# A change to a kernel

A Trainium2 kernel in raw Bass. Each change is traced through the code before it is run; then its result is given, and at the end why.

## The inputs

From the reference program:

~~~python
D_MODEL = 1024
BATCH = 1
SEQ = 512
DEPTH = 1
CHUNK = 64
CONV_K = 4
GDN_HEADS = 8
GDN_DK = 128
GDN_DV = 128
SSD_INNER = D_MODEL
SSD_HEADDIM = 64
SSD_HEADS = SSD_INNER // SSD_HEADDIM
SSD_GROUPS = 4
SSD_HPG = SSD_HEADS // SSD_GROUPS
SSD_STATE = 128
RET_HEADS = 4
RET_DK = 128
RET_DV = 256
ROPE_BASE = 10000.0
N_BRANCH = 3
MEM_LEN = 256
XA_HEADS = 4
XA_DH = D_MODEL // XA_HEADS
N_EXPERTS = 16
N_EXPERT_GROUPS = 4
EXPERTS_PER_GROUP = N_EXPERTS // N_EXPERT_GROUPS
TOP_K = 2
D_EXPERT = 512
MOE_BLOCK = 128
DN_ALPHA = (2 * DEPTH) ** 0.25
DN_BETA = (8 * DEPTH) ** -0.25
LN_EPS = 1e-5
RMS_EPS = 1e-6
GDN_QKV = 2 * GDN_HEADS * GDN_DK + GDN_HEADS * GDN_DV
SSD_XBC = SSD_INNER + 2 * SSD_GROUPS * SSD_STATE
SPLIT_SIZES = (GDN_QKV, GDN_HEADS * GDN_DV, GDN_HEADS, GDN_HEADS,
               SSD_XBC, SSD_INNER, SSD_HEADS,
               RET_HEADS * RET_DK, RET_HEADS * RET_DK, RET_HEADS * RET_DV, RET_HEADS * RET_DV,
               N_BRANCH * D_MODEL)
~~~

The reference program's inputs, by name, type and shape:

~~~text
x: float32 [1, 512, 1024]
mem: float32 [1, 256, 1024]
mix_w_in: float32 [1, 1024, 13344]
gdn_conv_w: float32 [1, 4, 3072]
gdn_a_log: float32 [1, 8]
gdn_dt_bias: float32 [1, 8]
gdn_norm_w: float32 [1, 128]
ssd_conv_w: float32 [1, 4, 2048]
ssd_conv_b: float32 [1, 2048]
ssd_a_log: float32 [1, 16]
ssd_dt_bias: float32 [1, 16]
ssd_d: float32 [1, 16]
ssd_norm_w: float32 [1, 1024]
w_proj_gdn: float32 [1, 1024, 1024]
w_proj_ssd: float32 [1, 1024, 1024]
w_proj_ret: float32 [1, 1024, 1024]
mix_w_out: float32 [1, 1024, 1024]
ln_mix_g: float32 [1, 1024]
ln_mix_b: float32 [1, 1024]
xa_w_q: float32 [1, 1024, 1024]
xa_w_k: float32 [1, 1024, 1024]
xa_w_v: float32 [1, 1024, 1024]
xa_w_o: float32 [1, 1024, 1024]
ln_xa_g: float32 [1, 1024]
ln_xa_b: float32 [1, 1024]
router_w: float32 [1024, 16]
router_b: float32 [16]
moe_w_gate: float32 [1, 16, 1024, 512]
moe_w_up: float32 [1, 16, 1024, 512]
moe_w_down: float32 [1, 16, 512, 1024]
ln_moe_g: float32 [1, 1024]
ln_moe_b: float32 [1, 1024]
~~~

## The kernel

This version passes the check below. Parts that the changes do not touch are left out, as marked.

~~~python
import concourse.bass as bass
from concourse import mybir
from contextlib import ExitStack
import numpy as np
D = 1024
S = 512
P = 128
KT = D // P
NT = S // P
GH = 8
SG, SR = 4, 4
SH = SG * SR
# ... lines 13 to 64 left out
class Count:
    def __init__(self, eng, sem, per, turn=0, base=0):
        self.eng, self.sem, self.n, self.per, self.turn, self.base = eng, sem, 0, per, turn, base
    def __call__(self, ins):
        self.n += 1
        ins.then_inc(self.sem, 1)
        self.eng.wait_ge(self.sem, self.turn * self.per + (self.base + self.n))
    def done(self):
        assert self.n == self.per, (self.n, self.per)
def program(nc, t, out, x2_dram, y_dram):
# ... lines 75 to 78 left out
    with ctx:
# ... lines 80 to 145 left out
        class Products:
# ... lines 147 to 186 left out
            def split_hi(self, act, j, i, hi):
                act.wait_ge(w_loaded[j], (i + (self.us[j] + 1)) * 16)
                nc.scalar.activation(hi[j % len(hi)], ring[:, j], ACT.Copy).then_inc(hi_ready[j % 2], 1)
            def split_lo(self, eng, unit, j, i, hi):
                eng.wait_ge(hi_ready[j % 2], self.split_count(j, i))
                unit.tensor_tensor(ringlo[:, j], ring[:, j], hi[j % len(hi)].bitcast(f32), ALU.subtract).then_inc(lo_ready[j % 2], 1)
# ... lines 193 to 350 left out
        end_phase()
        with ExitStack() as c2:
            def b2(name, shape, dt=f32):
                return c2.enter_context(nc.sbuf_tensor("r_" + name, shape, dt))
            t1, t2 = b2("t1", [P, 2, 4, 64]), b2("t2", [P, 2, 4, 64])
            qk = b2("qk", [P, NT, 2, P])
            qr, kr = qk[:, :, 0, :], qk[:, :, 1, :]
            qd, kd = b2("qd", [P, NT, P]), b2("kd", [P, NT, P])
            hi6 = b2("hi", [P, 6, KT, P], f32r)
            hi = [hi6[:, j] for j in range(6)]
            kT, qT, qdT, M = [b2(n_, [P, S]) for n_ in ("kT", "qT", "qdT", "M")]
            v = b2("v", [P, NT, 2, P])
            gh, gt, sg = b2("gh", [P, 2, S]), b2("gt", [P, 2, S]), b2("sg", [P, 2, S])
            St = b2("St", [P, 3, 2 * P])
            bn, mv = b2("bn", [P, NT, 6]), b2("mv", [P, NT, 2])
            var, rs = b2("var", [P, NT]), b2("rs", [P, NT])
            on = b2("on", [P, NT, 2, P])
            names = ("rot rot_done kd_done tokT_psum tokT_done score_psum m_done v_done gh_done gt_done sg_done kv_psum state o_psum "
                     "stat stat_all rs_in rs_out on_ready oT_psum y_done").split()
            q_ = {n_: sem("r_" + n_) for n_ in names}
            g = ret_g
            with nc.Block() as block:
                @block.sync
                def _(sp_):
                    in_turns(sp_, RH, lambda i, more: [g.load_next(sp_, j, i) for j in range(6)] if more else None)
                    for j in range(6):
                        g.wait_used(sp_, j, RH - 1)
                        ssd_g.load_first(sp_, j)
                @block.tensor
                def _(pe):
                    def body(i, more):
                        for half in range(2):
                            g.pair_tokens3(pe, 2, half, i, hi6[:, 2:4], xsplit, xlo)
                        pe.wait_ge(q_["y_done"], i * 2)
                        for j, src in enumerate((kr, qr, qd)):
                            pe.wait_ge(q_["rot_done"], i * 5 + (4, 4, 5)[j])
                            for n in range(NT):
                                ins = nc.tensor.transpose(psum[2 + j][:, n * P:(n + 1) * P], src[:, n, :], ident)
                            ins.then_inc(q_["tokT_psum"], 1)
                        pe.wait_ge(q_["tokT_done"], i * 3 + 3)
                        for n in range(NT):
                            c = slice(n * P, (n + 1) * P)
                            ins = nc.tensor.matmul(psum[2][:, c], kT[:, c], qT[:, c], start=True, stop=True)
                        ins.then_inc(q_["score_psum"], 1)
                        g.features3(pe, 4, i, hi, xsplit, xlo)
                        pe.wait_ge(q_["v_done"], i * 2 + 2)
                        pe.wait_ge(q_["kd_done"], i + 1)
                        for n in range(NT - 1):
                            bank, c0 = psum[3 + n // 2], (n % 2) * 256
                            ins = nc.tensor.matmul(bank[:, c0:c0 + 256], kd[:, n, :], v[:, n].rearrange("p a c -> p (a c)"), start=True, stop=True)
                        ins.then_inc(q_["kv_psum"], 1)
                        g.features3(pe, 5, i, hi, xsplit, xlo)
                        pe.wait_ge(q_["m_done"], i + 1)
                        pe.wait_ge(q_["state"], i * 3 + 3)
                        for n in range(NT):
                            c = slice(n * P, (n + 1) * P)
                            bank, c0 = psum[6 + n // 2], (n % 2) * 256
                            if n:
                                nc.tensor.matmul(bank[:, c0:c0 + 256], qdT[:, c], St[:, n - 1, :], start=True, stop=False)
                            ins = nc.tensor.matmul(bank[:, c0:c0 + 256], M[:, c], v[:, n].rearrange("p a c -> p (a c)"), start=(n == 0), stop=True)
                        ins.then_inc(q_["o_psum"], 1)
                        if more:
                            for half in range(2):
                                g.pair_tokens3(pe, 0, half, i + 1, hi6[:, 0:2], xsplit, xlo)
                        pe.wait_ge(q_["on_ready"], i + 1)
                        for a in range(2):
                            for n in range(NT):
                                ins = nc.tensor.transpose(psum[3 + a][:, n * P:(n + 1) * P], on[:, n, a, :], ident)
                            ins.then_inc(q_["oT_psum"], 1)
                    for half in range(2):
                        g.pair_tokens3(pe, 0, half, 0, hi6[:, 0:2], xsplit, xlo)
                    in_turns(pe, RH, body)
                @block.scalar
                def _(act):
                    def body(i, more):
# ... lines 426 to 433 stand in the diff
                            g.wait_read(act, 2 + a, i)
                            act.sem_inc(q_["v_done"], 1)
                        if more:
                            for j in range(2):
                                g.split_hi(act, j, i + 1, hi)
                        for a in range(2):
                            g.wait_ready(act, 4 + a, i)
                            if a == 0:
                                act.wait_ge(q_["y_done"], i * 2)
# ... lines 443 to 461 stand in the diff
                    cos, sin = [cst[:, c:c + NT * 64].rearrange("p (n c) -> p n c", n=NT) for c in (K_COS, K_SIN)]
                    def rotate(b, i):
                        g.wait_ready(dve, b, i)
                        n = slice(2 * b, 2 * b + 2)
                        ps = psum[b][:, :].rearrange("p (n a c) -> p n a c", n=2, a=4)
                        for tmp, table, done in ((t1, cos, q_["rot"]), (t2, sin, g_free[b])):
                            nc.vector.tensor_tensor(tmp[:, :, :, :], ps, table[:, n].unsqueeze(2).to_broadcast([P, 2, 4, 64]), ALU.mult).then_inc(done, 1)
                        g.wait_read(dve, b, i)
                        dve.wait_ge(q_["rot"], i * 2 + (b + 1))
                        a1, a2 = [x_[:, :, :, :].rearrange("p n (j a) c -> p n j a c", j=2) for x_ in (t1, t2)]
                        nc.vector.tensor_tensor(qk[:, n, :, 0:64], a1[:, :, :, 0, :], a2[:, :, :, 1, :], ALU.subtract).then_inc(q_["rot_done"], 1)
                        nc.vector.tensor_tensor(qk[:, n, :, 64:128], a1[:, :, :, 1, :], a2[:, :, :, 0, :], ALU.add).then_inc(q_["rot_done"], 1)
                        dve.wait_ge(q_["rot_done"], i * 5 + (2 * b + 2))
                    def decayed(i):
                        nc.vector.tensor_scalar(qd[:, :, :], qr, cst[:, ds(i + K_RCUM, 1)], None, ALU.mult).then_inc(q_["rot_done"], 1)
                        nc.vector.tensor_scalar(kd[:, :, :], kr, cst[:, ds(i + K_RKW, 1)], P ** -0.5, ALU.mult, ALU.mult).then_inc(q_["kd_done"], 1)
                    def body(i, more):
                        dve.wait_ge(q_["score_psum"], i + 1)
                        nc.vector.tensor_tensor(v3(M[:, :]), v3(psum[2][:, :]), cst[:, ds(i * P + K_RDEC, P)].unsqueeze(1).to_broadcast([P, NT, P]),
                                                ALU.mult).then_inc(q_["m_done"], 1)
                        dve.wait_ge(q_["kv_psum"], i + 1)
                        for n in range(NT - 1):
                            kv = psum[3 + n // 2][:, (n % 2) * 256:(n % 2) * 256 + 256]
                            if n == 0:
                                nc.vector.tensor_copy(St[:, 0, :], kv).then_inc(q_["state"], 1)
                            else:
                                dve.wait_ge(q_["state"], i * 3 + n)
                                nc.vector.scalar_tensor_tensor(out=St[:, n, :], in0=St[:, n - 1, :], scalar=cst[:, ds(i + K_RTOT, 1)], in1=kv,
                                                               op0=ALU.mult, op1=ALU.add).then_inc(q_["state"], 1)
                        for a in range(2):
                            g.wait_read(dve, 4 + a, i)
                            nc.vector.scalar_tensor_tensor(out=sg[:, a, :], in0=gt[:, a, :], scalar=1.0, in1=gh[:, a, :], op0=ALU.add, op1=ALU.mult).then_inc(q_["sg_done"], 1)
                        dve.wait_ge(q_["o_psum"], i + 1)
                        for n in range(NT):
                            nc.vector.bn_stats(bn[:, n, :], psum[6 + n // 2][:, (n % 2) * 256:(n % 2) * 256 + 256]).then_inc(q_["stat"], 1)
                        dve.wait_ge(q_["stat"], i * 8 + 4)
                        dve.sem_inc(q_["stat_all"], 1)
                        for n in range(NT):
                            nc.vector.bn_aggr(mv[:, n, :], bn[:, n, :]).then_inc(q_["stat"], 1)
                        dve.wait_ge(q_["stat"], i * 8 + 8)
                        nc.vector.tensor_scalar(var[:, :], mv[:, :, 1], LN_EPS, None, ALU.add).then_inc(q_["rs_in"], 1)
                        dve.wait_ge(q_["rs_out"], i + 1)
                        for n in range(NT):
                            ins = nc.vector.tensor_scalar(on[:, n].rearrange("p a c -> p (a c)"), psum[6 + n // 2][:, (n % 2) * 256:(n % 2) * 256 + 256],
                                                          mv[:, n, 0:1], rs[:, n:n + 1], ALU.subtract, ALU.mult)
                        ins.then_inc(q_["on_ready"], 1)
                        if more:
                            rotate(0, i + 1)
                            rotate(1, i + 1)
                            decayed(i + 1)
                        dve.wait_ge(q_["sg_done"], i * 2 + 2)
                        for a in range(2):
                            dve.wait_ge(q_["oT_psum"], i * 2 + (a + 1))
                            nc.vector.tensor_tensor(yT[:, 2, ds(i * 2 + a, 1), :].rearrange("p a c -> p (a c)"), psum[3 + a][:, :], sg[:, a, :], ALU.mult).then_inc(q_["y_done"], 1)
                    for j in range(4):
# ... lines 517 to 522 stand in the diff
        with ExitStack() as c2:
            def b2(name, shape, dt=f32):
                return c2.enter_context(nc.sbuf_tensor("s_" + name, shape, dt))
            acc, th, fm = b2("acc", [P, 4, S]), b2("th", [P, 4, S]), b2("fm", [P, 4, S])
            zh, zt = b2("zh", [P, NT, 2, P]), b2("zt", [P, NT, 2, P])
            sz = zt
            xs, bt = b2("xs", [P, NT, 2, P]), b2("bt", [P, NT, P])
            v, vk, y = b2("v", [P, NT, 256]), b2("vk", [P, NT, 256]), b2("y", [P, NT, 256])
            lla, dec = b2("lla", [P, SR, NT, P]), b2("dec", [P, SR, S])
            M = dec
            hi4 = b2("hi", [P, 4, KT, P], f32r)
            hi = [hi4[:, b] for b in (2, 3, 0, 1, 0, 1)]
            St, ts = b2("St", [P, 3, 256]), b2("ts", [P, 2, 256])
            yi = zh[:, 0:3].rearrange("p n a c -> p n (a c)")
            ssq, rs = b2("ssq", [P, NT]), b2("rs", [P, NT])
            names = ("conv_acc conv_th conv_fm fm_done cv zh_done zt_done sz_done tok_psum tok_done lla_ready dec_psum dec_ready score_psum m_done "
                     "v_done vk_done kv_psum st state y_psum yw sq_done rs_in rs_out on_ready oT_psum y_done").split()
            q_ = {n_: sem("s_" + n_) for n_ in names}
            g = ssd_g
            with nc.Block() as block:
                @block.sync
                def _(sp_):
                    in_turns(sp_, SG, lambda i, more: [g.load_next(sp_, j, i) for j in range(6)] if more else None)
                    for j in range(4):
                        g.wait_used(sp_, j, SG - 1)
                        gdn_g.load_first(sp_, j)
                @block.tensor
                def _(pe):
                    def decays(i, r):
                        pe.wait_ge(q_["lla_ready"], i * 4 + (r + 1))
                        if r >= 2:
                            pe.wait_ge(q_["dec_ready"], i * 4 + (r - 1))
                        b = psum[6 + r % 2]
                        for n in range(NT):
                            nc.tensor.matmul(b[:, n * P:(n + 1) * P], lla[:, r, n, :], cst[:, K_U:K_U + P], start=(n == 0), stop=False, skip_group_check=True)
                        nc.tensor.matmul(b[:, :], identb[:, :], negb[:, :, :].rearrange("p n c -> p (n c)"), start=False, stop=True,
                                         skip_group_check=True).then_inc(q_["dec_psum"], 1)
                    def body(i, more):
                        for j in range(3):
                            pe.wait_ge(q_["fm_done"], i * 4 + (j + 1))
                            for n in range(NT):
                                ins = nc.tensor.transpose(psum[2 + j][:, n * P:(n + 1) * P], fm[:, j, n * P:(n + 1) * P], ident)
                            ins.then_inc(q_["tok_psum"], 1)
                        pe.wait_ge(q_["yw"], i * 7)
                        decays(i, 0)
                        decays(i, 1)
                        g.pair_tokens3(pe, 4, 0, i, hi4[:, 0:2], xsplit, xlo)
                        pe.wait_ge(q_["fm_done"], i * 4 + 4)
                        for n in range(NT):
                            c = slice(n * P, (n + 1) * P)
                            ins = nc.tensor.matmul(psum[5][:, c], fm[:, 2, c], fm[:, 3, c], start=True, stop=True)
                        ins.then_inc(q_["score_psum"], 1)
                        decays(i, 2)
                        decays(i, 3)
                        pe.wait_ge(q_["tok_done"], i * 3 + 3)
                        pe.wait_ge(q_["vk_done"], i + 1)
                        for n in range(NT - 1):
                            bank, c0 = psum[2 + n // 2], (n % 2) * 256
                            ins = nc.tensor.matmul(bank[:, c0:c0 + 256], bt[:, n, :], vk[:, n, :], start=True, stop=True)
                        ins.then_inc(q_["kv_psum"], 1)
                        g.pair_tokens3(pe, 4, 1, i, hi4[:, 0:2], xsplit, xlo)
                        pe.wait_ge(q_["m_done"], i * 4 + 4)
                        for n in range(NT):
                            for r in range(SR):
                                c0 = (n % 2) * 256 + r * 64
                                ins = nc.tensor.matmul(psum[6 + n // 2][:, c0:c0 + 64], M[:, r, n * P:(n + 1) * P], v[:, n, r * 64:(r + 1) * 64], start=True, stop=True)
                        ins.then_inc(q_["y_psum"], 1)
                        pe.wait_ge(q_["state"], i * 3 + 3)
                        for n in range(1, NT):
                            c0 = (n % 2) * 256
                            ins = nc.tensor.matmul(psum[4 + n // 2][:, c0:c0 + 256], fm[:, 3, n * P:(n + 1) * P], St[:, n - 1, :], start=True, stop=True)
                        ins.then_inc(q_["y_psum"], 1)
                        if more:
                            for j in range(3):
                                g.features3(pe, j, i + 1, hi, xsplit, xlo)
                        pe.wait_ge(q_["on_ready"], i + 1)
                        for a in range(2):
                            for n in range(NT):
                                ins = nc.tensor.transpose(psum[2 + a][:, n * P:(n + 1) * P], vk[:, n, a * P:(a + 1) * P], ident)
                            ins.then_inc(q_["oT_psum"], 1)
                        if more:
                            for j in range(3, 4):
                                g.features3(pe, j, i + 1, hi, xsplit, xlo)
                        pe.wait_ge(q_["y_done"], i * 2 + 2)
                    for j in range(4):
                        g.features3(pe, j, 0, hi, xsplit, xlo)
                    in_turns(pe, SG, body)
                @block.scalar
                def _(act):
                    def conv(j, i):
# ... lines 613 to 618 stand in the diff
                        for j, dst in enumerate((xs[:, :, 0, :], xs[:, :, 1, :], bt[:, :, :])):
# ... lines 620 to 627 stand in the diff
                            for j in range(2):
                                g.split_hi(act, j, i + 1, hi)
                        for a in range(2):
                            g.wait_ready(act, 4 + a, i)
                            nc.scalar.activation(zh[:, 2 * a:2 * a + 2].rearrange("p n a c -> p (n a c)"), psum[a][:, :], ACT.Copy, scale=0.5).then_inc(q_["zh_done"], 1)
                            nc.scalar.activation(zt[:, 2 * a:2 * a + 2].rearrange("p n a c -> p (n a c)"), psum[a][:, :], ACT.Tanh, scale=0.5).then_inc(g_free[a], 1)
                        if more:
                            g.split_hi(act, 2, i + 1, hi)
                            g.split_hi(act, 3, i + 1, hi)
                            conv(0, i + 1)
                        act.wait_ge(q_["yw"], i * 7 + 7)
                        nc.scalar.activation(v[:, :, :], y[:, :, :], ACT.Square).then_inc(q_["sq_done"], 1)
                        if more:
                            conv(1, i + 1)
                        for a in range(2):
                            act.wait_ge(q_["oT_psum"], i * 2 + (a + 1))
                            nc.scalar.activation(yT[:, 1, ds(i * 2 + a, 1), :].rearrange("p a c -> p (a c)"), psum[2 + a][:, :], ACT.Copy,
                                                 scale=nw_s[:, ds(i * 2 + a, 1)]).then_inc(q_["y_done"], 1)
                        if more:
                            conv(2, i + 1)
                            conv(3, i + 1)
                    for j in range(4):
                        g.split_hi(act, j, 0, hi)
                    for j in range(4):
                        conv(j, 0)
                    in_turns(act, SG, body)
                @block.gpsimd
                def _(pool):
                    def log_decays(i):
                        for r in range(SR):
# ... lines 658 to 665 stand in the diff
                            pool.wait_ge(q_["dec_psum"], i * 4 + 4)
                            log_decays(i + 1)
                            for j in range(2, 4):
# ... lines 669 to 674 stand in the diff
                    return ap.unsqueeze(3).to_broadcast([P, ap.shape[1], 4, 64])
                def r4(ap):
                    return ap.rearrange("p n (r c) -> p n r c", r=4)
                @block.vector
                def _(dve):
                    def conv(j, i):
                        ch = (i * 2, i * 2 + 1, i + 8, i + 12)[j]
                        dve.wait_ge(q_["conv_acc"], i * 4 + (j + 1))
                        p = psum[j % 2]
                        for m in (1, 2):
                            nc.vector.scalar_tensor_tensor(out=acc[:, j, m:S], in0=p[:, 0:S - m], scalar=cw_s[:, 3 - m, ds(ch, 1)],
                                                           in1=acc[:, j, m:S], op0=ALU.mult, op1=ALU.add).then_inc(q_["conv_fm"], 1)
                            dve.wait_ge(q_["conv_fm"], i * 8 + (2 * j + m))
                        nc.vector.scalar_tensor_tensor(out=acc[:, j, 3:S], in0=p[:, 0:S - 3], scalar=cw_s[:, 0, ds(ch, 1)],
                                                       in1=acc[:, j, 3:S], op0=ALU.mult, op1=ALU.add).then_inc(g_free[j % 2], 1)
                    def silu(j, i):
                        dve.wait_ge(q_["conv_th"], i * 4 + (j + 1))
                        nc.vector.scalar_tensor_tensor(out=fm[:, j, :], in0=th[:, j, :], scalar=1.0, in1=acc[:, j, :], op0=ALU.add, op1=ALU.mult).then_inc(q_["fm_done"], 1)
                    def body(i, more):
                        link = Count(dve, q_["cv"], 5, i)
                        dve.wait_ge(q_["tok_done"], i * 3 + 3)
                        xs4 = xs[:, :, :, :].rearrange("p n a (b c) -> p n (a b) c", b=2)
                        nc.vector.tensor_tensor(r4(v[:, :, :]), xs4, heads(sp[:, :, ds(i * 4 + 8, 4)]), ALU.mult).then_inc(q_["v_done"], 1)
                        dve.wait_ge(q_["v_done"], i + 1)
                        nc.vector.tensor_tensor(r4(vk[:, :, :]), r4(v[:, :, :]), heads(ekw[:, :, ds(i * 4 + 8, 4)]), ALU.mult).then_inc(q_["vk_done"], 1)
                        dve.wait_ge(q_["score_psum"], i + 1)
                        for r in range(SR):
                            dve.wait_ge(q_["dec_ready"], i * 4 + (r + 1))
                            nc.vector.tensor_tensor(M[:, r, :], psum[5][:, :], dec[:, r, :], ALU.mult).then_inc(q_["m_done"], 1)
                        dve.wait_ge(q_["kv_psum"], i + 1)
                        for n in range(NT - 1):
                            kv = psum[2 + n // 2][:, (n % 2) * 256:(n % 2) * 256 + 256]
                            if n == 0:
                                nc.vector.tensor_copy(St[:, 0, :], kv).then_inc(q_["state"], 1)
                            else:
                                dve.wait_ge(q_["state"], i * 3 + n)
                                link(nc.vector.tensor_tensor(ts[:, n - 1, :].rearrange("p (r c) -> p r c", r=4), St[:, n - 1, :].rearrange("p (r c) -> p r c", r=4),
                                                             etot[:, n, ds(i * 4 + 8, 4)].unsqueeze(2).to_broadcast([P, 4, 64]), ALU.mult))
                                nc.vector.tensor_tensor(St[:, n, :], ts[:, n - 1, :], kv, ALU.add).then_inc(q_["state"], 1)
                        link(nc.vector.tensor_tensor(r4(y[:, :, :]), xs4, heads(par[:, ds(i * 4 + 48, 4)].unsqueeze(1).to_broadcast([P, NT, 4])), ALU.mult))
                        for a in range(2):
                            g.wait_read(dve, 4 + a, i)
                        link(nc.vector.scalar_tensor_tensor(out=sz[:, :, :, :].rearrange("p n a c -> p (n a c)"), in0=zt[:, :, :, :].rearrange("p n a c -> p (n a c)"),
                                                            scalar=1.0, in1=zh[:, :, :, :].rearrange("p n a c -> p (n a c)"), op0=ALU.add, op1=ALU.mult))
                        dve.wait_ge(q_["y_psum"], i * 2 + 2)
                        for b in range(2):
                            nc.vector.tensor_tensor(y[:, 2 * b:2 * b + 2, :].rearrange("p n c -> p (n c)"), y[:, 2 * b:2 * b + 2, :].rearrange("p n c -> p (n c)"),
                                                    psum[6 + b][:, :], ALU.add).then_inc(q_["yw"], 1)
                        for n in range(1, NT):
                            nc.vector.tensor_tensor(yi[:, n - 1, :].rearrange("p (r c) -> p r c", r=4), psum[4 + n // 2][:, (n % 2) * 256:(n % 2) * 256 + 256].rearrange("p (r c) -> p r c", r=4),
                                                    ecum[:, n, ds(i * 4 + 8, 4)].unsqueeze(2).to_broadcast([P, 4, 64]), ALU.mult).then_inc(q_["yw"], 1)
                        dve.wait_ge(q_["yw"], i * 7 + 5)
                        nc.vector.tensor_tensor(y[:, 1:NT, :], y[:, 1:NT, :], yi[:, :, :], ALU.add).then_inc(q_["yw"], 1)
                        dve.wait_ge(q_["yw"], i * 7 + 6)
                        nc.vector.tensor_tensor(y[:, :, :], y[:, :, :], sz[:, :, :, :].rearrange("p n a c -> p n (a c)"), ALU.mult).then_inc(q_["yw"], 1)
                        if more:
                            conv(0, i + 1)
                        dve.wait_ge(q_["sq_done"], i + 1)
                        link(nc.vector.tensor_reduce(ssq[:, :], v[:, :, :], AX.X, ALU.add))
                        nc.vector.tensor_scalar(ssq[:, :], ssq[:, :], 1.0 / 256, RMS_EPS, ALU.mult, ALU.add).then_inc(q_["rs_in"], 1)
                        if more:
                            silu(0, i + 1)
                        dve.wait_ge(q_["rs_out"], i + 1)
                        nc.vector.tensor_tensor(vk[:, :, :], y[:, :, :], rs[:, :].unsqueeze(2).to_broadcast([P, NT, 256]), ALU.mult).then_inc(q_["on_ready"], 1)
                        if more:
                            for j in range(1, 4):
                                conv(j, i + 1)
                                silu(j, i + 1)
                        link.done()
                    for j in range(4):
                        g.split_lo(dve, nc.vector, j, 0, hi)
# ... lines 746 to 751 stand in the diff
        end_phase()
        with ExitStack() as c2:
            def b2(name, shape, dt=f32):
                return c2.enter_context(nc.sbuf_tensor("g_" + name, shape, dt))
            acc, th = b2("acc", [P, 4, S]), b2("th", [P, 4, S])
            fm = b2("fm", [P, 4, S])
            sq = b2("sq", [P, 3, NT, P])
            ssq, rs = b2("ssq", [P, 12]), b2("rs", [P, 12])
            kn, kb, kbe, kd = [b2(n_, [P, NT, P]) for n_ in ("kn", "kb", "kbe", "kd")]
            qn, qd, vb = [b2(n_, [P, NT, P]) for n_ in ("qn", "qd", "vb")]
            knT, kbT, qnT, qdT = [b2(n_, [P, S]) for n_ in ("knT", "kbT", "qnT", "qdT")]
            lla, dec = b2("lla", [P, NT, P]), b2("dec", [P, S])
            AT, atT = b2("AT", [P, S]), b2("atT", [P, S])
            Cl = b2("Cl", [P, LEVELS - 1, S])
            T, TT, X = b2("T", [P, S]), b2("TT", [P, S]), b2("X", [P, S])
            nwT, vn = b2("nwT", [P, S]), b2("vn", [P, S])
            St = b2("St", [P, 3, P])
            on = b2("on", [P, S])
            names = ("conv_acc conv_th conv_fm fm_done tok_psum tok_norm rs_in rs_out tokT_psum tokT_done lla_ready dec_psum dec_ready "
                     "score_psum score_done cl_ready t0_psum lev_x_psum lev_x lev_y_psum lev_t wT_psum wT_ready vn_psum vn_ready kv_psum state "
                     "z_acc lev_tt x0 o_psum on_ready oT_psum y_done tok_sq g_dve g_lv").split()
            q_ = {n_: sem("g_" + n_) for n_ in names}
            g = gdn_g
            with nc.Block() as block:
                @block.sync
                def _(sp_):
                    in_turns(sp_, GH, lambda i, more: [g.load_next(sp_, j, i) for j in range(4)] if more else None)
                    for j in range(4):
                        g.wait_used(sp_, j, GH - 1)
                        mrg_g[0].load_first(sp_, j)
                @block.tensor
                def _(pe):
                    def four(dst, lhs, rhs):
                        for n in range(NT):
                            c = slice(n * P, (n + 1) * P)
                            ins = nc.tensor.matmul(dst[:, c], lhs[:, c], rhs[:, c], start=True, stop=True)
                        return ins
                    def turned(bank, src):
                        for n in range(NT):
                            ins = nc.tensor.transpose(bank[:, n * P:(n + 1) * P], src(n), ident)
                        return ins
                    def body(i, more):
                        def ahead(j, k0, k1):
                            if more:
                                g.features(pe, j, i + 1, xT, k0, k1)
                        for j in range(3):
                            if j == 2:
                                g.features(pe, 3, i, xT)
                            pe.wait_ge(q_["fm_done"], i * 4 + (j + 1))
                            turned(psum[2 + j], lambda n: fm[:, j, n * P:(n + 1) * P]).then_inc(q_["tok_psum"], 1)
                        pe.wait_ge(q_["lla_ready"], i + 1)
                        for n in range(NT):
                            nc.tensor.matmul(psum[5][:, n * P:(n + 1) * P], lla[:, n, :], cst[:, K_U:K_U + P], start=(n == 0), stop=False, skip_group_check=True)
                        nc.tensor.matmul(psum[5][:, :], identb[:, :], negb[:, :, :].rearrange("p n c -> p (n c)"), start=False, stop=True,
                                         skip_group_check=True).then_inc(q_["dec_psum"], 1)
                        pe.wait_ge(q_["on_ready"], i)
                        for j, src in enumerate((kn, kb, qn, qd)):
                            pe.wait_ge(q_["tok_norm"], i * 7 + (1, 2, 4, 5)[j])
                            turned(psum[(6, 7, 2, 3)[j]], lambda n: src[:, n, :]).then_inc(q_["tokT_psum"], 1)
                        ahead(0, 0, 2)
                        pe.wait_ge(q_["tokT_done"], i * 4 + 2)
                        four(psum[6], knT, kbT).then_inc(q_["score_psum"], 1)
                        ahead(0, 2, 3)
                        pe.wait_ge(q_["tokT_done"], i * 4 + 4)
                        four(psum[7], knT, qnT).then_inc(q_["score_psum"], 1)
                        ahead(0, 3, 6)
                        pe.wait_ge(q_["lev_tt"], i * 7 + 1)
                        turned(psum[4], lambda n: TT[:, n * P:(n + 1) * P]).then_inc(q_["t0_psum"], 1)
                        ahead(0, 6, 8)
                        for l in range(1, LEVELS):
                            pe.wait_ge(q_["cl_ready"], i * 6 + l)
                            pe.wait_ge(q_["lev_t"], i * 6 + l)
                            four(psum[5], Cl[:, l - 1], T).then_inc(q_["lev_x_psum"], 1)
                            ahead(1, l - 1, l)
                            pe.wait_ge(q_["lev_x"], i * 6 + l)
# ... lines 827 to 1023 left out
        with ExitStack() as c2:
# ... lines 1025 to 1040 left out
            with nc.Block() as block:
# ... lines 1042 to 1068 left out
                def _(act):
# ... lines 1070 to 1072 left out
                    mrg_g[0].split_hi(act, 0, 0, hi)
                    for k in range(KT):
                        nc.scalar.activation(xhi[:, k, :], xT[:, k, :], ACT.Copy).then_inc(q_["x_hi"], 1)
                    mrg_g[0].split_hi(act, 1, 0, hi)
                    for k in range(KT):
                        y_hi(0, k)
                    for b in range(3):
                        g = mrg_g[b]
                        def body(i, more):
                            for j in range(4):
# ... lines 1083 to 1086 left out
                                if nxt:
                                    nxt[0].split_hi(act, nxt[1], nxt[2], hi)
# ... lines 1089 to 1092 left out
                def _(dve):
# ... lines 1094 to 1101 left out
                    mrg_g[0].split_lo(dve, nc.vector, 0, 0, hi)
# ... lines 1103 to 1105 left out
                    mrg_g[0].split_lo(dve, nc.vector, 1, 0, hi)
                    for k in range(KT):
                        y_lo(0, k)
                    for b in range(3):
                        g = mrg_g[b]
                        def body(i, more):
                            for j in range(4):
# ... lines 1113 to 1123 left out
                                if nxt:
                                    nxt[0].split_lo(dve, nc.vector, nxt[1], nxt[2], hi)
# ... lines 1126 to 1151 left out
                v_hi, v_lo = [[sem(f"{tag}_w_{n_}{h}") for h in range(2)] for n_ in ("hi", "lo")]
# ... lines 1153 to 1244 left out
        with ExitStack() as c2:
# ... lines 1246 to 1258 left out
            with nc.Block() as block:
# ... lines 1260 to 1311 left out
                def _(act):
# ... lines 1313 to 1325 left out
                    def body(i, more):
# ... lines 1327 to 1330 left out
                        if more:
                            g.split_hi(act, 0, i + 1, hi)
                            g.split_hi(act, 1, i + 1, hi)
                        take(4, i)
                        take(5, i)
                        if more:
                            take(0, i + 1)
                            g.split_hi(act, 2, i + 1, hi)
# ... lines 1339 to 1341 left out
                        if more:
                            take(1, i + 1)
                            g.split_hi(act, 3, i + 1, hi)
# ... lines 1345 to 1350 left out
                    g.split_hi(act, 0, 0, hi)
                    g.split_hi(act, 1, 0, hi)
                    for j in range(4):
                        take(j, 0)
                        if j < 2:
                            g.split_hi(act, j + 2, 0, hi)
                    in_turns(act, XH, body)
                @block.vector
                def _(dve):
# ... lines 1360 to 1363 left out
                    def body(i, more):
# ... lines 1365 to 1373 left out
                        if more:
                            for j in range(4):
                                g.split_lo(dve, nc.vector, j, i + 1, hi)
                    for j in range(4):
                        g.split_lo(dve, nc.vector, j, 0, hi)
# ... lines 1379 to 1531 left out
        with ExitStack() as c2:
# ... lines 1533 to 1539 left out
            def expert_sems(tag):
                names = "turn idx xT_psum xT_hi xT_done gate_psum up_psum gt sg hid hT_psum hT_hi hT_done y_psum ye w_hi w_lo".split()
# ... lines 1542 to 1548 left out
            def split_hi(act, s, part, u, q):
                act.wait_ge(s[f"{parts_in[part]}{u}"], (q + 1) * 16)
                for c in range(CH):
                    nc.scalar.activation(chunk(whi[(1 - u, u, u)[part]], c), chunk(w[u][:, part], c), ACT.Copy).then_inc(s["w_hi"], 1)
            def split_lo(dve, s, part, u, first):
                for c in range(CH):
                    dve.wait_ge(s["w_hi"], first + (c + 1))
                    nc.vector.tensor_tensor(chunk(wlo[u][:, part], c), chunk(w[u][:, part], c), chunk(whi[(1 - u, u, u)[part]], c).bitcast(f32),
                                            ALU.subtract).then_inc(s["w_lo"], 1)
# ... lines 1558 to 1632 left out
            with nc.Block() as block:
                @block.sync
                def _(sp_):
# ... lines 1636 to 1641 left out
                    def rows_out(m, i, u):
                        sp_.wait_ge(main["ye"], m * 2 + 4)
                        sp_.sem_inc(main["turn"], 1)
                        sp_.dma_start(y_dram[ds(i * 256 + u * P, P), :], ye[:, u, :]).then_inc(main[f"stored{u}"], 16)
                    with sp_.Fori(0, NE // 2 - 1) as i:
                        for u in range(2):
                            m = i * 2 + u
                            sp_.wait_ge(main["gate_psum"], m + 1)
                            sp_.sem_inc(main["turn"], 1)
                            load_expert(sp_, w[u], i * 2 + (u + 2), 0, main[f"gate_in{u}"])
                            sp_.wait_ge(main["up_psum"], m + 1)
                            sp_.sem_inc(main["turn"], 1)
                            load_expert(sp_, w[u], i * 2 + (u + 2), 1, main[f"up_in{u}"])
                            sp_.wait_ge(main["y_psum"], m * 2 + 2)
                            sp_.sem_inc(main["turn"], 1)
# ... lines 1657 to 1663 left out
                    with sp_.Fori(0, NOV) as j:
                        with sp_.If(nov > j):
# ... lines 1666 to 1669 left out
                            sp_.sem_inc(over["turn"], 1)
                            sp_.dma_start(y_dram[ds(j * P + NE * P, P), :], ye[:, 0, :]).then_inc(over["stored0"], 16)
                            sp_.wait_ge(over["stored0"], (j + 2) * 16)
                            sp_.sem_inc(over["turn"], 1)
                @block.gpsimd
                def _(pool):
                    def gather(s, m, q, u, col):
                        nc.gpsimd.tensor_copy(idx[:, u:u + 1], col).then_inc(s["idx"], 1)
                        pool.wait_ge(s["idx"], m + 1)
                        pool.sem_inc(s["turn"], 1)
# ... lines 1680 to 1691 left out
                    with pool.Fori(0, NOV) as j:
                        with pool.If(nov > j):
# ... lines 1694 to 1696 left out
                            pool.sem_inc(over["turn"], 1)
# ... lines 1698 to 1721 left out
                def _(act):
                    def step(m, i, u, ahead):
                        if ahead:
                            act_rows(act, main, m + 1)
                            split_hi(act, main, 1, 1 - u, i + u)
# ... lines 1727 to 1730 left out
                        split_hi(act, main, 2, u, i)
                        if ahead == 2:
                            act.wait_ge(main["up_psum"], m + 2)
                            split_hi(act, main, 0, u, i + 1)
                    act_rows(act, main, 0)
                    for part in range(2):
                        split_hi(act, main, part, 0, 0)
                    act_gate(act, main, 0, 0)
                    act.wait_ge(main["up_psum"], 1)
                    split_hi(act, main, 0, 1, 0)
                    pairs(act, step)
                    nov = act.value_load(r_tab[0:1, 7:8], min_val=0, max_val=NOV)
                    with act.Fori(0, NOV) as j:
                        with act.If(nov > j):
                            act_rows(act, over, j)
                            for part in range(2):
                                split_hi(act, over, part, 0, j)
                            act_gate(act, over, j, 0)
                            act.wait_ge(over["up_psum"], j + 1)
                            split_hi(act, over, 2, 0, j)
                            act_hidden(act, over, j)
                @block.vector
                def _(dve):
                    def step(m, i, u, ahead):
                        first = before_step(m, ahead)
                        if ahead:
                            dve_rows(dve, main, m + 1)
                            split_lo(dve, main, 1, 1 - u, first)
                        dve_hT(dve, main, m)
                        split_lo(dve, main, 2, u, first + (CH if ahead else 0))
                        if ahead:
                            dve_hidden(dve, main, m + 1, 1 - u)
                        if ahead == 2:
                            split_lo(dve, main, 0, u, first + 2 * CH)
# ... lines 1765 to 1767 left out
                    for part in range(2):
                        split_lo(dve, main, part, 0, part * CH)
                    dve_hidden(dve, main, 0, 0)
                    split_lo(dve, main, 0, 1, 2 * CH)
# ... lines 1772 to 1776 left out
                    with dve.Fori(0, NOV) as j:
                        with dve.If(nov > j):
                            dve_rows(dve, over, j)
                            for part in range(2):
                                split_lo(dve, over, part, 0, j * 3 * CH + part * CH)
                            dve_hidden(dve, over, j, 0)
                            split_lo(dve, over, 2, 0, j * 3 * CH + 2 * CH)
# ... lines 1784 to 1858 left out
~~~

## The check

Each version is built for the chip and then run in the instruction-level simulator with its race detector on. The run must end, and the outputs must be finite and agree with the reference within bounds. A version can fail by a data race, a semaphore race, a deadlock, NaN or inf, wrong values, a read of memory that it has not written, or a refusal by the build. The simulator fills memory that was never written with NaN and refuses most reads of bytes that still belong to an earlier tile. The race detector takes semaphore waits and drains, with what follows from them, as order. Queue order serves between TensorE's matmuls and transposes, except in the row-tile case below; on another engine it does not order a compute instruction's write after an earlier compute instruction's read, whatever the distance. It also counts as data races, when nothing orders them, two engines on one PSUM bank and 32-partition quadrant, reads included; two matmuls from different row tiles of one tiling mode into one bank and quadrant; and two Pool instructions in which different Q7 cores both read or both write the same 16 partitions, the cores being counted from each operand's start partition. A wait on an engine's compute instruction covers its earlier compute instructions. Most reads of SBUF or PSUM bytes last written under another tensor's name are refused, padding included.

## Change 1, to the kernel above

~~~diff
--- before.py
+++ after.py
@@ -426,8 +426,6 @@
                         for j, (dst, sc) in enumerate(((kT, P ** -0.5), (qT, 1.0), (qdT, 1.0))):
                             act.wait_ge(q_["tokT_psum"], i * 3 + (j + 1))
                             nc.scalar.activation(dst[:, :], psum[2 + j][:, :], ACT.Copy, scale=sc).then_inc(q_["tokT_done"], 1)
-                        for j in range(4, 6):
-                            g.split_hi(act, j, i, hi)
                         for a in range(2):
                             g.wait_ready(act, 2 + a, i)
                             nc.scalar.activation(v[:, 2 * a:2 * a + 2].rearrange("p n a c -> p (n a c)"), psum[a][:, :], ACT.Copy).then_inc(g_free[a], 1)
@@ -443,19 +441,22 @@
                             nc.scalar.activation(gh[:, a, :], psum[a][:, :], ACT.Copy, scale=0.5).then_inc(q_["gh_done"], 1)
                             nc.scalar.activation(gt[:, a, :], psum[a][:, :], ACT.Tanh, scale=0.5).then_inc(g_free[a], 1)
                         if more:
-                            for j in range(2, 4):
+                            for j in range(2, 6):
                                 g.split_hi(act, j, i + 1, hi)
-                    for j in range(4):
+                    for j in range(6):
                         g.split_hi(act, j, 0, hi)
                     in_turns(act, RH, body)
                 @block.gpsimd
                 def _(pool):
                     def body(i, more):
-                        for j, turn in ((4, i), (5, i), (0, i + 1), (1, i + 1), (2, i + 1), (3, i + 1)):
-                            if more or j >= 4:
-                                g.split_lo(pool, nc.gpsimd, j, turn, hi)
+                        if more:
+                            for j in range(4):
+                                g.split_lo(pool, nc.gpsimd, j, i + 1, hi)
                         pool.wait_ge(q_["rs_in"], i + 1)
                         nc.gpsimd.tensor_tensor(rs[:, :], var[:, :], half[:, 0:NT], ALU.pow).then_inc(q_["rs_out"], 1)
+                        if more:
+                            for j in range(4, 6):
+                                g.split_lo(pool, nc.gpsimd, j, i + 1, hi)
                     in_turns(pool, RH, body)
                 @block.vector
                 def _(dve):
@@ -517,6 +518,8 @@
                         g.split_lo(dve, nc.vector, j, 0, hi)
                     rotate(0, 0)
                     rotate(1, 0)
+                    for j in range(4, 6):
+                        g.split_lo(dve, nc.vector, j, 0, hi)
                     decayed(0)
                     in_turns(dve, RH, body)
         end_phase()
@@ -613,6 +616,8 @@
                         ch = (i * 2, i * 2 + 1, i + 8, i + 12)[j]
                         g.wait_ready(act, j, i)
                         nc.scalar.activation(acc[:, j, :], psum[j % 2][:, :], ACT.Identity, scale=cw_s[:, 3, ds(ch, 1)], bias=cb_s[:, ds(ch, 1)]).then_inc(q_["conv_acc"], 1)
+                        if j >= 2:
+                            g.split_hi(act, j + 2, i, hi)
                         g.wait_read(act, j, i)
                         nc.scalar.activation(th[:, j, :], acc[:, j, :], ACT.Tanh).then_inc(q_["conv_th"], 1)
                     def body(i, more):
@@ -620,8 +625,6 @@
                             act.wait_ge(q_["tok_psum"], i * 3 + (j + 1))
                             nc.scalar.activation(dst, v3(psum[2 + j][:, :]), ACT.Copy).then_inc(q_["tok_done"], 1)
                         for r in range(SR):
-                            if r < 2:
-                                g.split_hi(act, 4 + r, i, hi)
                             act.wait_ge(q_["dec_psum"], i * 4 + (r + 1))
                             nc.scalar.activation(dec[:, r, :], psum[6 + r % 2][:, :], ACT.Exp).then_inc(q_["dec_ready"], 1)
                         if more:
@@ -658,8 +661,6 @@
                             nc.gpsimd.tensor_tensor(lla[:, r], cst[:, K_L:K_L + P].unsqueeze(1).to_broadcast([P, NT, P]),
                                                     la[:, :, ds(i * 4 + (8 + r), 1)].to_broadcast([P, NT, P]), ALU.mult).then_inc(q_["lla_ready"], 1)
                     def body(i, more):
-                        for j in (4, 5):
-                            g.split_lo(pool, nc.gpsimd, j, i, hi)
                         if more:
                             for j in range(2):
                                 g.split_lo(pool, nc.gpsimd, j, i + 1, hi)
@@ -669,6 +670,9 @@
                                 g.split_lo(pool, nc.gpsimd, j, i + 1, hi)
                         pool.wait_ge(q_["rs_in"], i + 1)
                         nc.gpsimd.tensor_tensor(rs[:, :], ssq[:, :], half[:, 0:NT], ALU.pow).then_inc(q_["rs_out"], 1)
+                        if more:
+                            for j in (4, 5):
+                                g.split_lo(pool, nc.gpsimd, j, i + 1, hi)
                     log_decays(0)
                     in_turns(pool, SG, body)
                 def heads(ap):
@@ -746,6 +750,8 @@
                     for j in range(4):
                         conv(j, 0)
                         silu(j, 0)
+                    for j in (4, 5):
+                        g.split_lo(dve, nc.vector, j, 0, hi)
                     in_turns(dve, SG, body)
                     for k in range(KT):
                         nc.vector.tensor_tensor(xT[:, k, :], xsplit[:, k, :].bitcast(f32), xlo[:, k, :].bitcast(f32), ALU.add)
~~~

### Trace

1. Hunks in order.
 - Retention act, body start: `split_hi(4..5, i)` removed. Touches hi6 slots 4,5 and hi_ready[0/1].
 - Retention act, body end: `range(2, 4)` becomes `range(2, 6)` for turn i+1, and the prologue becomes `range(6)`.
 - Retention pool: body now does lo 0..3 of i+1, the pow, then lo 4,5 of i+1. Touches ringlo and lo_ready.
 - Retention dve prologue: lo 4,5 of turn 0 added between `rotate(1, 0)` and `decayed(0)`.
 - SSD act `conv`: for j>=2, `split_hi(j + 2, i)` added after the Identity. Touches hi4 slots 0,1.
 - SSD act body: the split_hi calls in the decay loop removed.
 - SSD pool: lo 4,5 of i moved from body start to lo 4,5 of i+1 after the pow.
 - SSD dve prologue: lo 4,5 of turn 0 added after the silu loop.

2. Retention, hi_ready counts. `split_hi` increments `hi_ready[j % 2]` and `split_lo` waits on `split_count(j, i)`, whose body is left out, so the order of increments must be kept. Old even order: 0(0), 2(0) in the prologue, 4(0) in body 0, then 0(1), 2(1), 4(1). New: 0,2,4 of turn 0 in the prologue, then 0(1) after v, and 2(1), 4(1) at the end of body 0. The sequence is the same, so 4(0) is still the third even increment. Odd goes the same way with 1,3,5. In the last turn `more` is false, so nothing extra is counted: RH turns of three on each semaphore.

3. Retention, lo_ready counts with two writers. Turn 0 is now wholly dve: even 0,2,4 are increments 1..3. Pool's first even one, 0(1), is the fourth. Can pool's fourth land before dve's third? Pool waits for hi_ready of 0(1). Act raises that in body 0 only after `tokT_psum` reaches 3, whose last part needs `rot_done` >= 5. The fifth rot_done comes from `decayed(0)`, issued after dve's lo 4 and 5, and a wait on an engine's compute instruction covers its earlier compute instructions. So the increments are ordered. Later turns are all on pool, in order 0,1,2,3,4,5.

4. Retention, overwrite of hi[4], hi[5] and ringlo 4,5. hi6 has six separate slots. `split_hi(4, i+1)` comes after the act loop with `g.wait_ready(act, 4 + a, i)` for a=0,1. Those products are `features3(pe, 4, i...)` and `features3(pe, 5, i...)`, so PE has finished reading both slots and ringlo. Pool's lo 4 (i+1) waits on that hi, so it inherits the order. The printed lines close this even without the left-out `wait_used`. The old lo 4 (i) also read hi[4] before PE could use it.

5. Retention, liveness. Prologue: act needs w_loaded[4], w_loaded[5] for turn 0. For retention's own weights its sync only issues `load_next`, which follows a use, so the first loads come from earlier, left-out lines, and the old body 0 needed the same loads before PE could reach slot 4. Dve then waits on hi 4,5, which act issues with no dependence on dve. Body 0: pool lo 2,3 (1) waits for act, act waits for features 4,5 of turn 0, and these have dve's lo. Then pow, with `rs_in` from dve after `o_psum`, which needs no lo of turn 1. Afterwards lo 4,5 (1) waits only for act's splits of loaded weights, and sync can reload 4,5 once features 4,5 (0) ran. A middle turn is the same, with pool's previous body supplying lo 4,5. No cycle.

6. SSD, aliasing. `hi = [hi4[:, b] for b in (2, 3, 0, 1, 0, 1)]`, so hi[4] is hi[2]'s memory and hi[5] is hi[3]'s. Does the earlier `split_hi(4, i)` clobber hi[2]? In `conv(2, i)` it stands after `g.wait_ready(act, 2, i)`, i.e. after `features3(pe, 2, i)` finished. PE multiplies the low part too, so lo 2 had already read hi[2]. For j=3, `wait_ready(3, i)` covers hi[3]. Next direction: `split_hi(2, i+1)` over hi[4] remains after `g.wait_ready(act, 4 + a, i)` for both halves of `pair_tokens3(pe, 4, ...)`. Both directions are ordered.

7. SSD, hi_ready order. Prologue: 0,1,2,3, then conv(2,0) gives 4(0), conv(3,0) gives 5(0). Body 0: 0,1 (1), then 2,3 (1), then conv(2,1) and conv(3,1) give 4,5 (1) at the end. Even order 0,2,4,0,2,4 as before. The last turn calls no conv for i+1.

8. SSD, lo_ready writers. Dve supplies 0..5 of turn 0, pool the rest. Could pool's lo 0 (1) precede dve's lo 4 (0)? Act's `split_hi(0, 1)` follows the r loop, whose r=2 waits `dec_psum` 3. PE issues `decays(i, 2)` after `pair_tokens3(pe, 4, 0, 0)`, which needs lo 4 and 5: one half bank holds two token blocks of 256 features, so both weights enter (the body of `pair_tokens3` is left out). Hence dve's pair precedes pool's first increment.

9. SSD, liveness. Dve's prologue lo 4 needs conv(2,0) of act, already behind wait_ready(2), and lo 5 conv(3,0); these precede nothing that waits on them except PE's pair 4. In `conv`, split_hi sits between `conv_acc` and `g.wait_read`; it waits only for w_loaded[j+2], reloaded once pair 4 of the turn before ran. Pool in body i: lo 0..3 (i+1), pow, then lo 4,5 (i+1) waiting on act's conv(2,i+1). Act reaches that after `oT_psum`, which needs `on_ready`, which needs `rs_out`, and the pow stands before the wait. Features 2 and 3 of i+1 need lo 2,3, also before the pow. Pool's `log_decays(i+1)` is likewise ahead of the wait. No cycle.

10. SSD, ringlo 4,5. Lo 4 (i+1) follows hi 4 (i+1), which follows wait_ready(2, i+1), a PE product issued after both halves of pair 4 (i). Its reads of ringlo are finished. The last turn issues no orphan lo, so PE's waits and sync's reuse of slots 0..3 for gdn are unchanged.

11. Legality and values. The new dve calls use the same f32 SBUF subtraction as `split_lo(dve, nc.vector, j, 0, hi)` for j<4, on full partitions starting at 0; no PSUM operand goes to pool. No tensor is added, and hi[4], hi[5] are written by act before dve reads them by the hi_ready wait. The subtrahend and its bytes are the same, so results should not move.

12. Weighing. No fault was found. The riskiest new access is SSD's early write of hi4 slots 0,1 inside `conv`, closed by `g.wait_ready(act, j, i)` directly above it; second is the change of lo writer from dve to pool, closed in steps 3 and 8. The remaining doubt is in the left-out counting of `Products`, whose increment order is preserved. The forecast is a pass.

Verdict before the run: it passes the check (chance of passing: 88 in 100).

### Result

The version passed the check.

## Why change 1 passed

A near version failed with a semaphore race:

~~~text
SemaphoreRace: Pool (I-1102) increments semaphore 118:weight_lo0 from 2 to 3 and is not ordered after PE (I-391)'s wait for it >= 1, which can be met by DVE (I-1141) (incremented it to 1) and also by this update: on hardware the wait may pass after either.
~~~

From that version to this one:

~~~diff
--- before.py
+++ after.py
@@ -458,6 +458,4 @@
                             for j in range(4, 6):
                                 g.split_lo(pool, nc.gpsimd, j, i + 1, hi)
-                    for j in range(4, 6):
-                        g.split_lo(pool, nc.gpsimd, j, 0, hi)
                     in_turns(pool, RH, body)
                 @block.vector
@@ -521,4 +519,6 @@
                     rotate(0, 0)
                     rotate(1, 0)
+                    for j in range(4, 6):
+                        g.split_lo(dve, nc.vector, j, 0, hi)
                     decayed(0)
                     in_turns(dve, RH, body)
@@ -675,6 +675,4 @@
                                 g.split_lo(pool, nc.gpsimd, j, i + 1, hi)
                     log_decays(0)
-                    for j in (4, 5):
-                        g.split_lo(pool, nc.gpsimd, j, 0, hi)
                     in_turns(pool, SG, body)
                 def heads(ap):
@@ -753,4 +751,6 @@
                         conv(j, 0)
                         silu(j, 0)
+                    for j in (4, 5):
+                        g.split_lo(dve, nc.vector, j, 0, hi)
                     in_turns(dve, SG, body)
                     for k in range(KT):
~~~

The place that could most easily break is the low-part semaphore at the change of writer. In the retention prologue act now runs `for j in range(6):` before its body, without waiting for PE, and the dve splits slots 0 to 3. The near version let pool split slots 4 and 5 of turn 0. Nothing tied pool's slot 4 to PE's wait for slot 0, likely the pair the message names: `weight_lo0 from 2 to 3` against a wait `>= 1` that DVE's first increment can also meet.

The passing version puts `g.split_lo(dve, nc.vector, j, 0, hi)` for 4 and 5 before `decayed(0)`, so the dve alone makes even increments 1 to 3. Pool's first is the fourth. It waits for act's `split_hi` of slot 0 for turn 1, which follows `act.wait_ge(q_["tokT_psum"], i * 3 + (j + 1))`. The third transpose needs `rot_done` at 5, reached in `decayed(0)`, after the dve's slots 4 and 5. By the check's rule a wait on an engine's compute instruction covers its earlier compute instructions, so every dve increment comes before pool's.

The deciding rule fits the message: an increment must not be able to meet a wait meant for another engine's increment unless it is ordered after that wait or after the increments that the wait counts. Here the order of the two writers' increments serves.

On a chip. No chip run of this version is shown, and a pass in the simulator leaves that open.

The trace in hindsight. The forecast was right. Step 3 decided it: it asked whether pool's fourth increment could land before the dve's third and closed it through `rot_done` at 5. Recounted, the dve makes 0, 2 and 4 of turn 0, and pool's 0 of turn 1 is fourth.

Step 12 ranked the SSD slot reuse first and the change of writer second; the near version's run broke on the second.

Step 2 leaned on the unprinted `split_count`, and step 8 on the unprinted `pair_tokens3` waiting for both weights; the pass agrees with both on the simulator. The pass also agrees there with steps 5 and 9, which found no cycle.

To carry over. When increments of one counting semaphore are divided between two engines, check that the second engine's first increment is ordered, for every wait it could meet early, behind that wait or behind the increments that the wait counts; a wait on other data, such as the high part, need not give that.
